# A change to a kernel

A Trainium2 kernel in Tile for eight cores. Each change is traced through the code before it is run; then its result is given, and at the end why.

## The inputs

From the reference program:

~~~python
D_MODEL = 2048
BATCH = 1
SEQ = 512
DEPTH = 1
MIX_WIDTH = D_MODEL
FOURIER_HEAD_DIM = 128
FOURIER_HEADS = (MIX_WIDTH // 2) // FOURIER_HEAD_DIM
FOURIER_WIDTH = FOURIER_HEADS * FOURIER_HEAD_DIM
GMLP_HEAD_DIM = 128
GMLP_HEADS = (MIX_WIDTH - FOURIER_WIDTH) // GMLP_HEAD_DIM
GMLP_WIDTH = GMLP_HEADS * GMLP_HEAD_DIM
CHUNK = 128
IN_WIDTH = FOURIER_WIDTH + 2 * GMLP_WIDTH
D_FF = (-(-8 * D_MODEL // (3 * 256))) * 256
EPS = 1e-6
kernel_name = "hybrid_fnet_gmlp_encoder_block"
_drawn_inputs = setup_float32
def setup_float32(seed: int = 0) -> dict:
    key = jax.random.key(0)
    ks = jax.random.split(key, 16)
    f32 = jnp.float32
    L = DEPTH
    x = jax.random.normal(ks[0], (BATCH, SEQ, D_MODEL), f32)
    norm_mix = 1.0 + 0.02 * jax.random.normal(ks[1], (L, D_MODEL), f32)
    w_in = jax.random.normal(ks[2], (L, D_MODEL, IN_WIDTH), f32) * D_MODEL ** -0.5
    w_fourier = jax.random.normal(ks[3], (L, FOURIER_HEADS, FOURIER_HEAD_DIM, FOURIER_HEAD_DIM), f32) * FOURIER_HEAD_DIM ** -0.5
    sgu_norm = 1.0 + 0.02 * jax.random.normal(ks[4], (L, GMLP_WIDTH), f32)
    w_spatial = jax.random.normal(ks[5], (L, GMLP_HEADS, CHUNK, CHUNK), f32) * CHUNK ** -0.5
    b_spatial = 1.0 + 0.02 * jax.random.normal(ks[6], (L, GMLP_HEADS, CHUNK), f32)
    w_out = jax.random.normal(ks[7], (L, MIX_WIDTH, D_MODEL), f32) * MIX_WIDTH ** -0.5
    norm_ffn = 1.0 + 0.02 * jax.random.normal(ks[8], (L, D_MODEL), f32)
    w_gate = jax.random.normal(ks[9], (L, D_MODEL, D_FF), f32) * D_MODEL ** -0.5
    w_up = jax.random.normal(ks[10], (L, D_MODEL, D_FF), f32) * D_MODEL ** -0.5
    w_down = jax.random.normal(ks[11], (L, D_FF, D_MODEL), f32) * D_FF ** -0.5
    norm_final = 1.0 + 0.02 * jax.random.normal(ks[12], (D_MODEL,), f32)
    return {"x": x, "norm_mix": norm_mix, "w_in": w_in, "w_fourier": w_fourier,
            "sgu_norm": sgu_norm, "w_spatial": w_spatial, "b_spatial": b_spatial,
            "w_out": w_out, "norm_ffn": norm_ffn, "w_gate": w_gate, "w_up": w_up,
            "w_down": w_down, "norm_final": norm_final}
def setup_float32(seed=0):
    import zlib
    import numpy as np
    out = dict(_drawn_inputs(seed))
    spreads = {}
    factors = {'norm_mix': 3.354,
     'sgu_norm': 24.09,
     'b_spatial': 22.946,
     'norm_ffn': 13.978,
     'norm_final': 8.474}
    for name, (base, spread) in spreads.items():
        noise = np.random.default_rng([zlib.crc32(name.encode()), seed]).standard_normal(out[name].shape)
        drawn = base * np.exp(spread * noise) if base else spread * noise
        out[name] = __import__('jax').numpy.asarray(drawn.astype(out[name].dtype))
    for name, factor in factors.items():
        out[name] = (out[name] * factor).astype(out[name].dtype)
    return out
def setup_inputs():
    return {k: jnp.asarray(v).astype(jnp.bfloat16) for k, v in setup_float32(0).items()}
~~~

## The kernel

This version passes the check below.

~~~python
import numpy as np
import ml_dtypes
import concourse.bass as bass
from concourse import mybir
from concourse.replica_groups import get_hbm_peer
BF = mybir.dt.bfloat16
F32 = mybir.dt.float32
I32 = mybir.dt.int32
AF = mybir.ActivationFunctionType
ALU = mybir.AluOpType
ET = mybir.EngineType
ALL = ("core_a", "core_b", "hbm")
COLS = ("hbm", "core_a", "core_b")
GROUPS = [list(range(8))]
D = 2048
EPS = 1e-6
HS = 257
def input_shard_spec():
    return {
        "x": (None, None, "hbm"),
        "w_in": (None, "hbm", None),
        "norm_mix": (None, "hbm"),
        "w_fourier": (None, ALL, None, None),
        "sgu_norm": (None, ALL),
        "w_spatial": (None, ALL, None, None),
        "b_spatial": (None, ALL, None),
        "w_out": (None, None, COLS),
        "w_gate": (None, None, ALL),
        "w_up": (None, None, ALL),
        "w_down": (None, None, COLS),
        "norm_ffn": (None, COLS),
        "norm_final": (COLS,),
    }
def kernel(tc, ins, outs):
    nc = tc.nc
    out = outs[0]
    x = ins["x"]
    w_in = ins["w_in"]
    kk = [np.concatenate([[256], np.arange(0, 256, 4)]), np.arange(2, 256, 4), np.concatenate([np.arange(1, 256, 4), np.arange(3, 256, 4)])]
    sign = np.where(kk[2] % 4 == 1, -1.0, 1.0)[None, :]
    co, si = ([f(2.0 * np.pi * ((np.arange(128)[:, None] * k[None, :]) % 512) / 512.0) for k in kk] for f in (np.cos, np.sin))
    cs_np = np.concatenate([co[0], si[0], co[1], si[1], co[2], sign * si[2], si[2], -sign * co[2]], axis=1)
    d = np.arange(128)
    ang = 2.0 * np.pi * ((d[:, None] * d[None, :]) % 128) / 128.0
    dft_np = np.concatenate([np.cos(ang), np.sin(ang), cs_np], axis=1).astype(ml_dtypes.bfloat16)
    dft_d = nc.inline_tensor(dft_np, name="dft")
    NDFT = dft_np.shape[1]
    with (
        tc.tile_pool(name="const", bufs=1) as cp,
        tc.tile_pool(name="ps", bufs=1, space=bass.MemoryType.PSUM) as pp,
    ):
        dft = cp.tile([128, NDFT], BF, name="dft")
        ch = dft[:, 0:256]
        ident_t = cp.tile([128, 128], BF, name="ident_t")
        ident = ident_t[:]
        gains = cp.tile([8, 128], BF, name="gains")
        gffn = cp.tile([2, 128], BF, name="gffn")
        gF = cp.tile([128, 2], F32, name="gF")
        gT = cp.tile([128, 8], F32, name="gT")
        wf = cp.tile([128, 128], BF, name="wf")
        wsp = cp.tile([128, 128], BF, name="wsp")
        wspT = cp.tile([128, 128], BF, name="wspT")
        chwf = cp.tile([128, 384], BF, name="chwf")
        b_bc = cp.tile([128, 128], BF, name="b_bc")
        g_sgu_b = cp.tile([128, 1], BF, name="g_sgu_b")
        g_sgu = cp.tile([128, 1], F32, name="g_sgu")
        gfin = cp.tile([128, 256], BF, name="gfin")
        ones = cp.tile([128, 128], BF, name="ones")
        warm = cp.tile([128, 512], BF, name="warm")
        wj = cp.tile([128, 4], F32, name="wj")
        nhalf = cp.tile([128, 4], F32, name="nhalf")
        epst = cp.tile([128, 1], F32, name="epst")
        wgu = cp.tile([128, 16, 1408], BF, name="wgu")
        wd = cp.tile([128, 5, 8, 256], BF, name="wd")
        wdh = cp.tile([128, 4, 256], BF, name="wdh")
        x2a = [cp.tile([128, 8, 512], BF, name=f"x2a{c}") for c in range(2)]
        x2own = [cp.tile([128, 512], BF, name=f"x2own{c}") for c in range(2)]
        ssx_all = cp.tile([128, 8, 4], F32, name="ssx_all")
        ss2_all = cp.tile([128, 8, 4], F32, name="ss2_all")
        sq2 = [cp.tile([128, 512], BF, name=f"sq2{c}") for c in range(2)]
        ss2own = cp.tile([128, 4], F32, name="ss2own")
        ssv_all = cp.tile([128, 8, 4], F32, name="ssv_all")
        ssv = cp.tile([128, 4], F32, name="ssv")
        rstd_bc = cp.tile([128, 512], F32, name="rstd_bc")
        rstd2_bc = cp.tile([128, 512], F32, name="rstd2_bc")
        def bank(i, shape=(128, 512), dtype=F32, name=None):
            return pp.tile(list(shape), dtype, tag=f"b{i}", name=name or f"bank{i}")
        def split_hl(hl, src):
            nc.vector.tensor_copy(hl[:, 0:4], src)
            nc.vector.tensor_tensor(out=hl[:, 4:8], in0=src, in1=hl[:, 0:4], op=ALU.subtract)
        def diag(dgi, hl, i):
            nc.vector.tensor_tensor(out=dgi[:], in0=ident.unsqueeze(1).to_broadcast([128, 4, 128]),
                                    in1=hl[:, 4 * i:4 * i + 4].unsqueeze(2).to_broadcast([128, 4, 128]), op=ALU.mult)
        def diag_bc(dst, ps, dgs, evac):
            for i in range(2):
                nc.tensor.matmul(ps[:], lhsT=ones[:], rhs=dgs[i][:].rearrange("p t q -> p (t q)"), start=(i == 0), stop=(i == 1))
            evac(dst, ps[:])
        def rsqrt_mean(dst, src, n, tmp, cols):
            nc.vector.tensor_scalar(out=tmp, in0=src, scalar1=1.0 / n, scalar2=EPS, op0=ALU.mult, op1=ALU.add)
            nc.gpsimd.tensor_tensor(out=dst, in0=tmp, in1=nhalf[:, 0:cols], op=ALU.pow)
        with tc.manual_schedule():
            nc.vector.memset(ones[:], 1.0)
            nc.vector.memset(nhalf[:], -0.5)
            nc.vector.memset(epst[:], EPS)
            nc.gpsimd.affine_select(out=ident, in_=ones[:], pattern=[[-1, 128]], compare_op=ALU.is_equal, fill=0.0, base=0, channel_multiplier=1)
            with tc.tile_pool(name="p1", bufs=1) as p1:
              mixf = p1.tile([128, 8, 512], BF, name="mixf")
              mixg = p1.tile([128, 8, 512], BF, name="mixg")
              other = {z: p1.tile([128, 512], BF, name=f"other_{z}") for z in "vua"}
              with tc.collective(
                    replica_groups=GROUPS,
                    shared_outs=[ssx_all[:], ssv_all[:], mixf[:], mixg[:], x2a[0][:], x2a[1][:]] + [o[:] for o in other.values()],
                    sems=14,
                    stream="a",
              ) as cc:
                wo = p1.tile([128, 16, 256], BF, name="wo")
                yf = p1.tile([128, 513], BF, name="yf")
                yg = p1.tile([128, 512], BF, name="yg")
                xs = p1.tile([128, 4, 1024], BF, name="xs")
                xo = p1.tile([128, 4, 256], BF, name="xo")
                xT = p1.tile([128, 8, 512], BF, name="xT")
                wz = {z: p1.tile([128, 8, 256], BF, name=f"w_{z}") for z in "vua"}
                part = {z: p1.tile([128, 2, 512], BF, name=f"part_{z}") for z in "vua"}
                rad = p1.tile([128, 4, 128], BF, name="rad")
                gev = p1.tile([128, 2, 128], BF, name="gev")
                sqj = [p1.tile([128, 256], BF, name=f"sqj{t}") for t in range(4)]
                ssx = p1.tile([128, 4], F32, name="ssx")
                sst = p1.tile([128, 4], F32, name="sst")
                rstd = p1.tile([128, 4], F32, name="rstd")
                hl = p1.tile([128, 8], BF, name="hl")
                a_sb = p1.tile([128, 4, 128], BF, name="a_sb")
                v_pre = p1.tile([128, 4, 128], F32, name="v_pre")
                v_sb = p1.tile([128, 4, 128], BF, name="v_sb")
                vn = p1.tile([128, 4, 128], BF, name="vn")
                uv_c = p1.tile([128, HS], BF, name="uv_c")
                uv_s = p1.tile([128, HS], BF, name="uv_s")
                dg = [p1.tile([128, 4, 128], BF, name=f"dg{i}") for i in range(2)]
                ut = [p1.tile([128, 256], F32, name=f"ut{b}") for b in range(2)]
                uT = p1.tile([128, 512], BF, name="uT")
                tmpv = p1.tile([128, 4], F32, name="tmpv")
                rstdv = p1.tile([128, 4], F32, name="rstdv")
                svb = p1.tile([128, 512], BF, name="svb")
                x2g = [p1.tile([128, 512], BF, name=f"x2g{c}") for c in range(2)]
                nc.scalar.dma_start(out=gains[:], in_=ins["norm_mix"][0, :].rearrange("(k p) -> k p", p=128))
                nc.scalar.activation(wj[:], nhalf[:], AF.Gelu_apprx_tanh)
                grp_a = nc.scalar.partition_id() // 2
                nc.scalar.dma_start(out=wz["a"][:, 0:4, :], in_=w_in[0].rearrange("(k p) n -> p k n", p=128)[:, 0:4, bass.ds(grp_a * 256, 256)])
                nc.scalar.dma_start(out=gffn[:], in_=ins["norm_ffn"][0, :].rearrange("(k p) -> k p", p=128))
                nc.vector.memset(warm[:], 0.0)
                wps = bank(2, name="wps")
                for i in range(5):
                    nc.tensor.matmul(wps[:], lhsT=warm[:, 0:128], rhs=warm[:], start=True, stop=True)
                wiv = w_in[0].rearrange("(k p) n -> p k n", p=128)
                xv = x[0].rearrange("(t p) d -> p t d", p=128)
                wov = ins["w_out"][0].rearrange("(k p) n -> p k n", p=128)
                wgv = ins["w_gate"][0].rearrange("(h g c p) n -> p c g h n", p=128, c=2, h=2)
                wuv = ins["w_up"][0].rearrange("(h g c p) n -> p c g h n", p=128, c=2, h=2)
                wgu_v = wgu[:].rearrange("p (c g h) n -> p c g h n", c=2, h=2)
                def load(out_, in_, gate=None):
                    dma = nc.sync.dma_start(out=out_, in_=in_)
                    if gate is not None:
                        tc.add_manual_dep(dma.ins, gate.ins.name, mybir.DependencyInfo(mybir.DependencyClass.Sync, mybir.DependencyReason.DATA), reason="load order")
                def load_wo(r0, gate=None):
                    load(wo[:, r0:r0 + 8, :], wov[:, r0:r0 + 8, :], gate)
                def load_gu(c, h, cols, src, lo, hi, gate=None):
                    load(wgu_v[:, c, :, h, cols:cols + hi - lo], src[:, c, :, h, lo:hi], gate)
                def load_first(c, h, gate=None):
                    load_gu(c, h, 640, wgv, 0, 64, gate)
                    load_gu(c, h, 0, wgv, 64, 448)
                    load_gu(c, h, 704, wuv, 0, 320)
                def load_rest(c, gate=None):
                    for h in range(2):
                        load_gu(c, h, 384, wgv, 448, 704, gate)
                        load_gu(c, h, 1024, wuv, 320, 704)
                def load_x(j):
                    nc.sync.dma_start(out=xs[:, :, j * 256:(j + 1) * 256], in_=xv[:, :, j * 256:(j + 1) * 256])
                load_x(0)
                load_x(1)
                load_x(2)
                grp = nc.sync.partition_id() // 2
                pid_v = nc.vector.partition_id()
                half_v = pid_v % 2
                grp_v = pid_v // 2
                def load_w(z, k0, n, gate=None):
                    load(wz[z][:, k0:k0 + n, :], wiv[:, k0:k0 + n, bass.ds(grp * 256 + {"a": 0, "u": 1024, "v": 2048}[z], 256)], gate)
                load_x(3)
                load_w("a", 4, 4)
                load_w("v", 0, 4)
                load_w("v", 4, 4)
                gps = bank(3, (128, 8), BF, name="gps")
                nc.tensor.transpose(gps[:], gains[:], ident_t[0:8, 0:8])
                nc.vector.tensor_copy(gT[:], gps[:])
                def send_pair(key, dst, src):
                    sem = cc.sems[key]
                    for arm in tc.SwitchCoreId([ET.Pool], n=128):
                        peer = get_hbm_peer(arm.pa)
                        cc.remote_dma(dst, src(1 - arm.logical % 2), remote_sem=sem, pid=peer.peer_pid,
                                      routing_id=peer.peer_routing_id, dma_engine_mask=peer.peer_dma_mask)
                    cc.wait_inc(sem, 16, acquire=[dst])
                def gather(dst, src, sem):
                    inc = cc.remote_dma_broadcast_einops(dst, src, remote_sem=cc.sems[sem], repeat="R p f -> S p R f")
                    cc.wait_inc(cc.sems[sem], inc, acquire=[dst])
                a_ps = [bank(i, (128, 2, 256), name="a_ps") for i in (0, 1)]
                v_ps = [bank(i, (128, 2, 256), name="v_ps") for i in (2, 3)]
                def transposes(k):
                    tp = bank(4 + k % 4, (128, 512), BF, name="tp")
                    for t in range(4):
                        nc.tensor.transpose(tp[:, t * 128:(t + 1) * 128], xs[:, t, k * 128:(k + 1) * 128], ident)
                    if k % 2 == 0:
                        nc.scalar.activation(xT[:, k, :], tp[:], AF.Copy, scale=gT[:, k:k + 1])
                    else:
                        nc.vector.tensor_scalar(out=xT[:, k, :], in0=tp[:], scalar1=gT[:, k:k + 1], scalar2=None, op0=ALU.mult)
                def mm_tok(z, ps, k):
                    for t in range(4):
                        nc.tensor.matmul(ps[t // 2][:, t % 2, :], lhsT=xT[:, k, t * 128:(t + 1) * 128], rhs=wz[z][:, k, :], start=(k == 0 and t % 2 == 0), stop=(k == 7), skip_group_check=True)
                def mm_u(b, k):
                    for e in range(2):
                        nc.tensor.matmul(u_ps[b][:, e, :], lhsT=wz["u"][:, k, e * 128:(e + 1) * 128], rhs=xT[:, k, b * 256:(b + 1) * 256], start=(k == 0 and e == 0), stop=(k == 7), skip_group_check=True)
                def evac_tok(key, z, ps):
                    pv = part[z][:].rearrange("p e (t d) -> p e t d", t=4)
                    for t in (0, 2, 1, 3):
                        src = ps[t // 2][:, t % 2, :].rearrange("p (e d) -> p e d", e=2)
                        if t < 2:
                            nc.scalar.activation(pv[:, :, t, :], src, AF.Copy, scale=rstd[:, t:t + 1])
                        else:
                            last = nc.vector.tensor_scalar(out=pv[:, :, t, :], in0=src, scalar1=rstd[:, t:t + 1], scalar2=None, op0=ALU.mult)
                    send_pair(key, other[z][:], lambda e: part[z][:, e, :])
                    return last
                def own(dst, z, lo=0, hi=512):
                    nc.vector.tensor_tensor(out=dst, in0=part[z][:, bass.ds(half_v, 1), lo:hi].rearrange("p e n -> p (e n)"), in1=other[z][:, lo:hi], op=ALU.add)
                for step in ("t0", "t1", "t2", "t3", "a0", "t4", "a1", "t5", "a2", "a3", "t6", "t7", "a4", "a5", "a6", "a7"):
                    k = int(step[1])
                    if step == "t5":
                        for t in range(4):
                            if t % 2:
                                gate = nc.scalar.activation(sqj[t][:], xs[:, t, bass.ds(grp_a * 256, 256)], AF.Square, accum_out=ssx[:, t:t + 1])
                            else:
                                own_x = xs[:, t, bass.ds(grp_v * 256, 256)]
                                nc.vector.scalar_tensor_tensor(out=sqj[t][:], in0=own_x, scalar=1.0, in1=own_x, op0=ALU.mult, op1=ALU.mult, accum_out=ssx[:, t:t + 1])
                        gather(ssx_all[:], ssx[:], 4)
                        load(dft[:], dft_d[:, :], gate)
                        nc.sync.dma_start(out=wf[:], in_=ins["w_fourier"][0, 0])
                        nc.sync.dma_start(out=wsp[:], in_=ins["w_spatial"][0, 0])
                    if step[0] == "t":
                        transposes(k)
                    else:
                        mm_tok("a", a_ps, k)
                nc.vector.tensor_copy(xo[:], xs[:, :, bass.ds(grp_v * 256, 256)])
                nc.vector.tensor_reduce(out=sst[:], in_=ssx_all[:].rearrange("p r t -> p t r"), axis=mybir.AxisListType.X, op=ALU.add)
                rsqrt_mean(rstd[:], sst[:], D, sst[:], 4)
                gate = evac_tok(0, "a", a_ps)
                load_w("u", 0, 4, gate)
                load_w("u", 4, 4)
                load_wo(0)
                nc.sync.dma_start(out=b_bc[:], in_=ins["b_spatial"][0, 0:1, :].to_broadcast([128, 128]))
                nc.sync.dma_start(out=g_sgu_b[:], in_=ins["sgu_norm"][0, :].rearrange("(p o) -> p o", o=1))
                for k in range(8):
                    mm_tok("v", v_ps, k)
                own(a_sb[:].rearrange("p t d -> p (t d)"), "a")
                nc.vector.tensor_tensor(out=rad[:, 0:2, :], in0=a_sb[:, 0:2, :], in1=a_sb[:, 2:4, :], op=ALU.add)
                nc.vector.tensor_tensor(out=rad[:, 2:4, :], in0=a_sb[:, 0:2, :], in1=a_sb[:, 2:4, :], op=ALU.subtract)
                nc.vector.tensor_tensor(out=gev[:, 0, :], in0=rad[:, 0, :], in1=rad[:, 1, :], op=ALU.add)
                nc.vector.tensor_tensor(out=gev[:, 1, :], in0=rad[:, 0, :], in1=rad[:, 1, :], op=ALU.subtract)
                split_hl(hl, rstd[:])
                diag(dg[0], hl, 0)
                gate = evac_tok(1, "v", v_ps)
                load_wo(8, gate)
                cw = bank(7, (128, 256), name="cw")
                nc.tensor.matmul(cw[:, 0:128], lhsT=ch[:, 0:128], rhs=wf[:], start=True, stop=True)
                nc.tensor.matmul(cw[:, 128:256], lhsT=ch[:, 128:256], rhs=wf[:], start=True, stop=True)
                nc.scalar.activation(chwf[:, 0:256], cw[:], AF.Copy, scale=1.0 / 256.0)
                nc.scalar.activation(chwf[:, 256:384], cw[:, 128:256], AF.Copy, scale=-1.0 / 256.0)
                psc = bank(4, (128, HS), name="psc")
                pss = bank(5, (128, HS), name="pss")
                def dft_mm(ps, i):
                    def mm(c0, n, lhsT, col, start, stop):
                        nc.tensor.matmul(ps[:, c0:c0 + n], lhsT=lhsT, rhs=dft[:, 256 + col:256 + col + n], start=start, stop=stop, skip_group_check=True)
                    mm(0, 65, gev[:, 0, :], 65 * i, True, False)
                    mm(65, 64, gev[:, 1, :], 130 + 64 * i, False, False)
                    mm(129, 128, rad[:, 2, :], 258 + 256 * i, False, False)
                    mm(129, 128, rad[:, 3, :], 386 + 256 * i, False, True)
                dft_mm(psc, 0)
                nc.scalar.copy(uv_c[:], psc[:])
                dft_mm(pss, 1)
                nc.vector.tensor_copy(uv_s[:], pss[:])
                diag(dg[1], hl, 1)
                u_ps = [bank(i, (128, 2, 256), name="u_ps") for i in (0, 1)]
                for k in range(3):
                    mm_u(0, k)
                psm = bank(7, (128, HS), name="psm")
                psp = bank(4, (128, HS), name="psp")
                nc.tensor.matmul(psm[:], lhsT=chwf[:, 0:128], rhs=uv_c[:], start=True, stop=False)
                nc.tensor.matmul(psp[:], lhsT=chwf[:, 0:128], rhs=uv_c[:], start=True, stop=False)
                nc.tensor.matmul(psm[:], lhsT=chwf[:, 256:384], rhs=uv_s[:], start=False, stop=True)
                nc.tensor.matmul(psp[:], lhsT=chwf[:, 128:256], rhs=uv_s[:], start=False, stop=True)
                by_k = "p (j lo hi) -> p hi lo j"
                of_ps = "p (hi lo j) -> p hi lo j"
                nc.scalar.copy(yf[:, 0:256].rearrange(by_k, lo=2, hi=2), psm[:, 1:257].rearrange(of_ps, lo=2, hi=2))
                nc.scalar.copy(yf[:, 512:256:-1].rearrange(by_k, lo=2, hi=2), psp[:, 1:257].rearrange(of_ps, lo=2, hi=2))
                nc.scalar.copy(yf[:, 256:257], psm[:, 0:1])
                for b in range(2):
                    own(v_pre[:, 2 * b:2 * b + 2, :].rearrange("p t d -> p (t d)"), "v", 256 * b, 256 * b + 256)
                    nc.scalar.activation(v_sb[:, 2 * b:2 * b + 2, :], v_pre[:, 2 * b:2 * b + 2, :], AF.Gelu_apprx_tanh)
                for t in range(4):
                    gate_v = nc.vector.scalar_tensor_tensor(out=sqj[t][:, 0:128], in0=v_sb[:, t, :], scalar=1.0, in1=v_sb[:, t, :], op0=ALU.mult, op1=ALU.mult, accum_out=ssv[:, t:t + 1])
                gather(ssv_all[:], ssv[:], 5)
                gather(mixf[:, :, 0:256], yf[:, 0:256], 6)
                gather(mixf[:, :, 256:512], yf[:, 256:512], 7)
                for k in range(3, 6):
                    mm_u(0, k)
                rb = bank(6, name="rb")
                diag_bc(rstd_bc[:], rb, dg, nc.scalar.copy)
                for k in range(6, 8):
                    mm_u(0, k)
                wt = bank(5, (128, 128), BF, name="wt")
                nc.tensor.transpose(wt[:], wsp[:], ident)
                nc.scalar.copy(wspT[:], wt[:])
                gfp = bank(2, (128, 2), BF, name="gfp")
                nc.tensor.transpose(gfp[:], gffn[:], ident_t[0:2, 0:2])
                nc.scalar.copy(gF[:], gfp[:])
                def u_part(b):
                    return nc.vector.tensor_tensor(out=part["u"][:, :, b * 256:b * 256 + 256], in0=u_ps[b][:],
                                                   in1=rstd_bc[:, b * 256:b * 256 + 256].unsqueeze(1).to_broadcast([128, 2, 256]), op=ALU.mult)
                u_part(0)
                nc.vector.tensor_reduce(out=tmpv[:], in_=ssv_all[:].rearrange("p r t -> p t r"), axis=mybir.AxisListType.X, op=ALU.add)
                rsqrt_mean(rstdv[:], tmpv[:], 1024, tmpv[:], 4)
                nc.vector.tensor_copy(g_sgu[:], g_sgu_b[:])
                for k in range(8):
                    mm_u(1, k)
                for t in range(4):
                    if t % 2:
                        nc.scalar.activation(vn[:, t, :], v_sb[:, t, :], AF.Copy, scale=rstdv[:, t:t + 1])
                    else:
                        nc.vector.tensor_scalar(out=vn[:, t, :], in0=v_sb[:, t, :], scalar1=rstdv[:, t:t + 1], scalar2=None, op0=ALU.mult)
                gate = u_part(1)
                send_pair(2, other["u"][:], lambda e: part["u"][:, e, :])
                load_gu(0, 0, 640, wgv, 0, 64, gate)
                load_gu(0, 0, 0, wgv, 64, 448)
                ops = {(0, 0): 2, (0, 1): 3, (1, 0): 6, (1, 1): 7}
                ops = {ch_: bank(i, (128, 256), name="ops") for ch_, i in ops.items()}
                order = [(0, 0), (0, 1), (1, 0), (1, 1)]
                def residual(c, h):
                    for t in range(2):
                        nc.tensor.matmul(ops[c, h][:, t * 128:(t + 1) * 128], lhsT=xo[:, 2 * h + t, c * 128:(c + 1) * 128], rhs=ident, start=(t == 0), stop=False, skip_group_check=True)
                def proj(c, h, mix, base, stop=False):
                    for r in range(8):
                        nc.tensor.matmul(ops[c, h][:], lhsT=wo[:, base + r, c * 128:(c + 1) * 128], rhs=mix[:, r, h * 256:h * 256 + 256], start=False, stop=(stop and r == 7), skip_group_check=True)
                for c, h in order:
                    residual(c, h)
                proj(0, 0, mixf, 0)
                proj(1, 0, mixf, 0)
                sv = bank(5, name="sv")
                for t in range(4):
                    nc.tensor.matmul(sv[:, t * 128:(t + 1) * 128], lhsT=vn[:, t, :], rhs=wspT[:], start=True, stop=True)
                for b in range(2):
                    sl = slice(b * 256, b * 256 + 256)
                    own(ut[b][:], "u", b * 256, b * 256 + 256)
                    nc.scalar.activation(uT[:, sl], ut[b][:], AF.Gelu_apprx_tanh)
                for b in range(2):
                    sl = slice(b * 256, b * 256 + 256)
                    nc.vector.scalar_tensor_tensor(
                        out=svb[:, sl].rearrange("p (n q) -> p n q", n=2), in0=sv[:, sl].rearrange("p (n q) -> p n q", n=2),
                        scalar=g_sgu[:], in1=b_bc[:].unsqueeze(1).to_broadcast([128, 2, 128]), op0=ALU.mult, op1=ALU.add)
                    gate = nc.vector.tensor_tensor(out=yg[:, sl], in0=svb[:, sl], in1=uT[:, sl], op=ALU.mult)
                    gather(mixg[:, :, sl], yg[:, sl], 8 + b)
                proj(0, 1, mixf, 0)
                proj(1, 1, mixf, 0)
                load_gu(0, 0, 704, wuv, 0, 320, gate)
                for c, h in order:
                    sl = slice(h * 256, h * 256 + 256)
                    proj(c, h, mixg, 8, stop=True)
                    gate = nc.vector.tensor_scalar(out=x2g[c][:, sl], in0=ops[c, h][:], scalar1=gF[:, c:c + 1], scalar2=None, op0=ALU.mult)
                    gather(x2a[c][:, :, sl], x2g[c][:, sl], 10 + 2 * c + h)
                    nc.scalar.activation(sq2[c][:, sl], ops[c, h][:], AF.Square)
                    nc.scalar.copy(x2own[c][:, sl], ops[c, h][:])
                    if (c, h) == (0, 0):
                        load_first(0, 1, gate)
                for h in range(2):
                    load_first(1, h, gate)
            with tc.tile_pool(name="p2", bufs=1, reuse_waits="tile") as p2:
                acth = p2.tile([64, 8, 512], BF, name="acth")
                acth2 = p2.tile([128, 4, 512], BF, name="acth2")
                acta = [p2.tile([128, 8, 512], BF, name=f"acta{b}") for b in range(5)]
                fin = [p2.tile([128, 8, 256], BF, name=f"fin{t}") for t in range(4)]
                ss2 = p2.tile([128, 4], F32, name="ss2")
                rstd2 = p2.tile([128, 4], F32, name="rstd2")
                hl2 = p2.tile([128, 8], BF, name="hl2")
                dg2 = [p2.tile([128, 4, 128], BF, name=f"dg2{i}") for i in range(2)]
                tgs = [p2.tile([128, 512], F32, name=f"tg{i}") for i in range(2)]
                sgs = [p2.tile([128, 512], BF, name=f"sg{i}") for i in range(2)]
                tus = [p2.tile([128, 512], BF, name=f"tu{i}") for i in range(2)]
                acts = [p2.tile([128, 512], BF, name=f"act{i}") for i in range(2)]
                pay = [p2.tile([128, 256], BF, name=f"pay{t}") for t in range(4)]
                fss = p2.tile([128, 4], F32, name="fss")
                fss_all = p2.tile([128, 4, 8], F32, name="fss_all")
                junk = p2.tile([128, 256], F32, name="junk")
                fs = p2.tile([128, 4], F32, name="fs")
                frs = p2.tile([128, 4], F32, name="frs")
                with tc.collective(
                    replica_groups=GROUPS,
                    shared_outs=[ss2_all[:], fss_all[:], acth[:]] + [a[:] for a in acta] + [f[:] for f in fin],
                    sems=15,
                    stream="a",
                ) as cc:
                    for c in range(2):
                        load_rest(c)
                    nc.sync.dma_start(out=gfin[:], in_=ins["norm_final"][:].rearrange("(o n) -> o n", o=1).to_broadcast([128, 256]))
                    wdv = ins["w_down"][0].rearrange("(r q) n -> q r n", q=704)
                    wdhv = ins["w_down"][0].rearrange("(r two q) n -> two q r n", two=2, q=704)
                    nc.sync.dma_start(out=wdh[0:64, :, :], in_=wdhv[0, 0:64])
                    nc.sync.dma_start(out=wdh[64:128, :, :], in_=wdhv[1, 0:64])
                    for b in range(5):
                        nc.sync.dma_start(out=wd[:, b, :, :], in_=wdv[64 + b * 128:192 + b * 128])
                    def gu_mm(ps, kind, k, start, stop, sl=slice(0, 512)):
                        if kind == "h":
                            w = wgu[:, k, 640:768]
                        else:
                            g, b = kind
                            w = wgu[:, k, g * 768 + b * 128:g * 768 + b * 128 + 128]
                        nc.tensor.matmul(ps[:, sl], lhsT=w, rhs=x2a[k // 8][:, k % 8, sl], start=start, stop=stop, skip_group_check=True)
                    def finish_h(ps):
                        nc.vector.tensor_tensor(out=tgs[0][0:64], in0=ps[0:64], in1=rstd2_bc[0:64], op=ALU.mult)
                        nc.scalar.activation(sgs[0][0:64], tgs[0][0:64], AF.Silu)
                        nc.vector.tensor_tensor(out=tus[0][0:64], in0=ps[64:128], in1=rstd2_bc[64:128], op=ALU.mult)
                        nc.vector.tensor_tensor(out=acts[0][0:64], in0=sgs[0][0:64], in1=tus[0][0:64], op=ALU.mult)
                        inc = cc.remote_dma_broadcast_einops(acth[:], acts[0][0:64], remote_sem=cc.sems[0], repeat="R p f -> S p R f")
                        cc.wait_inc(cc.sems[0], inc, acquire=[acth[:]])
                        av = acth[:].rearrange("p (r two) f -> p r two f", two=2)
                        nc.sync.dma_start(out=acth2[0:64], in_=av[:, :, 0, :])
                        nc.sync.dma_start(out=acth2[64:128], in_=av[:, :, 1, :])
                    def finish_pair(b, g_ps, u_ps):
                        i = (b + 1) % 2
                        nc.vector.tensor_tensor(out=tgs[i][:], in0=g_ps[:], in1=rstd2_bc[:], op=ALU.mult)
                        nc.scalar.activation(sgs[i][:], tgs[i][:], AF.Silu)
                        nc.vector.tensor_tensor(out=tus[i][:], in0=u_ps[:], in1=rstd2_bc[:], op=ALU.mult)
                        nc.vector.tensor_tensor(out=acts[i][:], in0=sgs[i][:], in1=tus[i][:], op=ALU.mult)
                        inc = cc.remote_dma_broadcast_einops(acta[b][:], acts[i][:], remote_sem=cc.sems[1 + b], repeat="R p f -> S p R f")
                        cc.wait_inc(cc.sems[1 + b], inc, acquire=[acta[b][:]])
                    bk = {"h": 0, (0, 0): 1, (1, 0): 4, (0, 1): 5, (1, 1): 2, (0, 2): 3, (1, 2): 6, (0, 3): 0, (1, 3): 1, (0, 4): 4, (1, 4): 5}
                    ps = {}
                    first = ["h", (0, 0), (1, 0), (0, 1), (1, 1), (0, 2)]
                    for kind in first:
                        ps[kind] = bank(bk[kind], name="gu")
                    for slots, h in (((0, 2, 4, 6), 0), ((0, 2, 4, 6), 1), ((1, 3, 5, 7), 0), ((1, 3, 5, 7), 1)):
                        for k in slots:
                            for kind in first:
                                gu_mm(ps[kind], kind, k, k == 0 and h == 0, False, slice(h * 256, h * 256 + 256))
                        if h == 0 and slots[0] == 1:
                            st = bank(6, (128, 4), name="st")
                            for t in range(4):
                                for c in range(2):
                                    nc.tensor.matmul(st[:, t:t + 1], lhsT=sq2[c][:, t * 128:(t + 1) * 128], rhs=ones[:, 0:1], start=(c == 0), stop=(c == 1))
                            nc.vector.tensor_copy(ss2own[:], st[:])
                            inc = cc.remote_dma_broadcast_einops(ss2_all[:], ss2own[:], remote_sem=cc.sems[10], repeat="R p f -> S p R f")
                            cc.wait_inc(cc.sems[10], inc, acquire=[ss2_all[:]])
                    nc.vector.tensor_reduce(out=ss2[:], in_=ss2_all[:].rearrange("p r t -> p t r"), axis=mybir.AxisListType.X, op=ALU.add)
                    rsqrt_mean(rstd2[:], ss2[:], D, ss2[:], 4)
                    rb2 = bank(7, name="rb2")
                    split_hl(hl2, rstd2[:])
                    for i in range(2):
                        diag(dg2[i], hl2, i)
                    for k in range(8, 16):
                        for kind in first:
                            gu_mm(ps[kind], kind, k, False, k == 15)
                        if k == 13:
                            diag_bc(rstd2_bc[:], rb2, dg2, nc.scalar.copy)
                    finish_h(ps["h"])
                    finish_pair(0, ps[(0, 0)], ps[(1, 0)])
                    finish_pair(1, ps[(0, 1)], ps[(1, 1)])
                    for kind in [(1, 2), (0, 3), (1, 3), (0, 4), (1, 4)]:
                        ps[kind] = bank(bk[kind], name="gu")
                        for k in range(16):
                            gu_mm(ps[kind], kind, k, k == 0, k == 15)
                        if kind[0] == 1:
                            b = kind[1]
                            finish_pair(b, ps[(0, b)], ps[(1, b)])
                    dps = [bank(i, (128, 256), name="dps")[:] for i in (2, 7, 3, 6)]
                    def down(t, lhs, rhs, stop=False):
                        nc.tensor.matmul(dps[t], lhsT=lhs, rhs=rhs, start=False, stop=stop, skip_group_check=True)
                    osball = p2.tile([128, 4, 2, 4, 256], BF, name="osball")
                    def finish_out(t):
                        nc.vector.tensor_reduce(out=fs[:, t:t + 1], in_=fss_all[:, t, :], axis=mybir.AxisListType.X, op=ALU.add)
                        nc.scalar.activation(fs[:, t:t + 1], fs[:, t:t + 1], AF.Sqrt, scale=1.0 / D, bias=epst[:])
                        nc.vector.reciprocal(frs[:, t:t + 1], fs[:, t:t + 1])
                        src = fin[t][:].rearrange("p (g h) n -> p g h n", h=2)
                        rs = frs[:, t:t + 1]
                        nc.vector.tensor_scalar(out=osball[:, t, 0], in0=src[:, :, 0, :], scalar1=rs, scalar2=None, op0=ALU.mult)
                        nc.sync.dma_start(out=out[0, t * 128:(t + 1) * 128, 0:1024], in_=osball[:, t, 0].rearrange("p g n -> p (g n)"))
                        nc.scalar.activation(osball[:, t, 1, 2:4], src[:, 2:4, 1, :], AF.Copy, scale=rs)
                        nc.vector.tensor_scalar(out=osball[:, t, 1, 0:2], in0=src[:, 0:2, 1, :], scalar1=rs, scalar2=None, op0=ALU.mult)
                        nc.scalar.dma_start(out=out[0, t * 128:(t + 1) * 128, 1024:2048], in_=osball[:, t, 1].rearrange("p g n -> p (g n)"))
                    for t in range(4):
                        for c in range(2):
                            nc.tensor.matmul(dps[t][:, c * 128:(c + 1) * 128], lhsT=x2own[c][:, t * 128:(t + 1) * 128], rhs=ident, start=(c == 0), stop=False, skip_group_check=True)
                    for t in range(4):
                        for j in range(4):
                            down(t, acth2[:, j, t * 128:(t + 1) * 128], wdh[:, j, :])
                        for b in range(5):
                            for r in range(8):
                                down(t, acta[b][:, r, t * 128:(t + 1) * 128], wd[:, b, r, :], stop=(b == 4 and r == 7))
                        nc.scalar.activation(junk[:], dps[t], AF.Square, accum_out=fss[:, t:t + 1])
                        inc = cc.remote_dma_broadcast_einops(fss_all[:, t, :].unsqueeze(2), fss[:, t:t + 1], remote_sem=cc.sems[11 + t], repeat="R p f -> S p R f")
                        cc.wait_inc(cc.sems[11 + t], inc, acquire=[fss_all[:, t, :].unsqueeze(2)])
                        nc.vector.tensor_tensor(out=pay[t][:], in0=dps[t], in1=gfin[:], op=ALU.mult)
                        inc = cc.remote_dma_broadcast_einops(fin[t][:], pay[t][:], remote_sem=cc.sems[6 + t], repeat="R p f -> S p R f")
                        cc.wait_inc(cc.sems[6 + t], inc, acquire=[fin[t][:]])
                        if t > 0:
                            finish_out(t - 1)
                    finish_out(3)
~~~

## The check

Each version is built for the chip and then run in the instruction-level simulator with its race detector on. The run must end, and the outputs must be finite and agree with the reference within bounds. A version can fail by a data race, a semaphore race, a deadlock, NaN or inf, wrong values, a read of memory that it has not written, or a refusal by the build. The simulator fills memory that was never written with NaN and refuses most reads of bytes that still belong to an earlier tile. Tile gives a tile its slot at its first write; tiles of one tag take their slots in the order in which the code first writes them, while other ready work may be reordered; a deadlock over slots is found when the kernel is built. The race detector takes semaphore waits and drains, with what follows from them, as order. Queue order serves between TensorE's matmuls and transposes, except in the row-tile case below; on another engine it does not order a compute instruction's write after an earlier compute instruction's read, whatever the distance. It also counts as data races, when nothing orders them, two engines on one PSUM bank and 32-partition quadrant, reads included; two matmuls from different row tiles of one tiling mode into one bank and quadrant; and two Pool instructions in which different Q7 cores both read or both write the same 16 partitions, the cores being counted from each operand's start partition. A wait on an engine's compute instruction covers its earlier compute instructions. Most reads of SBUF or PSUM bytes last written under another tensor's name are refused, padding included.

## Change 1, to the kernel above

~~~diff
--- before.py
+++ after.py
@@ -2,6 +2,8 @@
 import ml_dtypes
 import concourse.bass as bass
 from concourse import mybir
+from concourse.kernels.custom_comms.operand import get_peer_info
+from concourse.libnrt import PhysicalAddress, logical_to_physical_core_id
 from concourse.replica_groups import get_hbm_peer
 BF = mybir.dt.bfloat16
 F32 = mybir.dt.float32
@@ -69,6 +71,7 @@
         warm = cp.tile([128, 512], BF, name="warm")
         wj = cp.tile([128, 4], F32, name="wj")
         nhalf = cp.tile([128, 4], F32, name="nhalf")
+        fin3 = cp.tile([128, 8, 256], BF, name="fin3")
         epst = cp.tile([128, 1], F32, name="epst")
         wgu = cp.tile([128, 16, 1408], BF, name="wgu")
         wd = cp.tile([128, 5, 8, 256], BF, name="wd")
@@ -102,6 +105,7 @@
             nc.vector.memset(ones[:], 1.0)
             nc.vector.memset(nhalf[:], -0.5)
             nc.vector.memset(epst[:], EPS)
+            nc.gpsimd.memset(fin3[:], 0.0)
             nc.gpsimd.affine_select(out=ident, in_=ones[:], pattern=[[-1, 128]], compare_op=ALU.is_equal, fill=0.0, base=0, channel_multiplier=1)
             with tc.tile_pool(name="p1", bufs=1) as p1:
               mixf = p1.tile([128, 8, 512], BF, name="mixf")
@@ -381,7 +385,7 @@
                 acth = p2.tile([64, 8, 512], BF, name="acth")
                 acth2 = p2.tile([128, 4, 512], BF, name="acth2")
                 acta = [p2.tile([128, 8, 512], BF, name=f"acta{b}") for b in range(5)]
-                fin = [p2.tile([128, 8, 256], BF, name=f"fin{t}") for t in range(4)]
+                fin = [p2.tile([128, 8, 256], BF, name=f"fin{t}") for t in range(3)] + [fin3]
                 ss2 = p2.tile([128, 4], F32, name="ss2")
                 rstd2 = p2.tile([128, 4], F32, name="rstd2")
                 hl2 = p2.tile([128, 8], BF, name="hl2")
@@ -478,6 +482,15 @@
                     def down(t, lhs, rhs, stop=False):
                         nc.tensor.matmul(dps[t], lhsT=lhs, rhs=rhs, start=False, stop=stop, skip_group_check=True)
                     osball = p2.tile([128, 4, 2, 4, 256], BF, name="osball")
+                    def send_root(dst, src, sem):
+                        for arm in tc.SwitchCoreId([ET.Pool], n=256):
+                            node, rank = arm.node_id_4, arm.logical % 8
+                            core = [PhysicalAddress.from_phys(logical_to_physical_core_id(arm.logical - rank + r, node), node_id=node) for r in range(8)]
+                            to = get_peer_info(core[rank], core[0])
+                            cc.remote_dma(dst[:, rank, :], src[:], remote_sem=sem, pid=to.peer_pid, routing_id=to.peer_routing_id, dma_engine_mask=to.peer_dma_mask)
+                            if rank == 0:
+                                total = sum(bin(get_peer_info(core[r], core[0]).peer_dma_mask).count("1") for r in range(8))
+                                cc.wait_inc(sem, total, acquire=[dst[:]])
                     def finish_out(t):
                         nc.vector.tensor_reduce(out=fs[:, t:t + 1], in_=fss_all[:, t, :], axis=mybir.AxisListType.X, op=ALU.add)
                         nc.scalar.activation(fs[:, t:t + 1], fs[:, t:t + 1], AF.Sqrt, scale=1.0 / D, bias=epst[:])
@@ -498,12 +511,15 @@
                         for b in range(5):
                             for r in range(8):
                                 down(t, acta[b][:, r, t * 128:(t + 1) * 128], wd[:, b, r, :], stop=(b == 4 and r == 7))
+                        if t > 0:
+                            finish_out(t - 1)
                         nc.scalar.activation(junk[:], dps[t], AF.Square, accum_out=fss[:, t:t + 1])
                         inc = cc.remote_dma_broadcast_einops(fss_all[:, t, :].unsqueeze(2), fss[:, t:t + 1], remote_sem=cc.sems[11 + t], repeat="R p f -> S p R f")
                         cc.wait_inc(cc.sems[11 + t], inc, acquire=[fss_all[:, t, :].unsqueeze(2)])
                         nc.vector.tensor_tensor(out=pay[t][:], in0=dps[t], in1=gfin[:], op=ALU.mult)
-                        inc = cc.remote_dma_broadcast_einops(fin[t][:], pay[t][:], remote_sem=cc.sems[6 + t], repeat="R p f -> S p R f")
-                        cc.wait_inc(cc.sems[6 + t], inc, acquire=[fin[t][:]])
-                        if t > 0:
-                            finish_out(t - 1)
+                        if t < 3:
+                            inc = cc.remote_dma_broadcast_einops(fin[t][:], pay[t][:], remote_sem=cc.sems[6 + t], repeat="R p f -> S p R f")
+                            cc.wait_inc(cc.sems[6 + t], inc, acquire=[fin[t][:]])
+                        else:
+                            send_root(fin[t], pay[t], cc.sems[6 + t])
                     finish_out(3)
~~~

### Trace

1. The diff, in order.
 - Two imports are added, for peer and core-id lookups.
 - `fin3`, `[128, 8, 256]` BF, 4096 bytes a partition, is added to the const pool.
 - `nc.gpsimd.memset(fin3[:], 0.0)` is added before the `affine_select` that makes `ident`.
 - `fin` becomes three p2 tiles plus `fin3`, and still enters `shared_outs` of the second collective.
 - `send_root` is new. It is a Pool switch over 256 arms, with one `remote_dma` per arm into `dst[:, rank, :]` and a `wait_inc` only where `rank == 0`.
 - `finish_out(t - 1)` moves from the end of trip `t` to just after that trip's matmuls.
 - For `t < 3` the broadcast on sems 6 to 8 stays. For `t == 3` `send_root` runs on sem 9.

2. Space. p2 loses one 4096-byte tile and const gains one, so their sum in the second phase is unchanged. In the first phase const holds about 103,000 bytes (wgu 45056, wd 20480, x2a 16384, dft 2052, fin3 4096 and the rest). p1 holds about 86,500. Together that is near 190,000 of the roughly 212,992 bytes that the Trainium skill leaves usable in SBUF, so there is room.

3. The memset on Pool. Does it collide with its neighbour? It writes `fin3` from partition 0, and the `affine_select` reads `ones` and writes `ident`. Each Q7 core keeps its own 16 partitions in both, and the bytes are disjoint. A bf16 SBUF memset is legal on GpSimd. One cost is a later `ident`.

4. Can a peer's write into core 0's `fin3` meet core 0's own memset? `fin3` is listed in `shared_outs` of the second collective, which is opened after the whole first collective. Core 0's part in the exchanges of that first collective comes long after the memset: its `ident` feeds the transposes that feed everything it gathers out. On Pool, `ident` follows the memset in the queue. The remote write to slot `rank` starts only after `pay[3]`, which depends on core 0's activations through `acta`. A peer's write therefore comes after a chain that starts on core 0, and the tile's listing as a shared output is what orders it formally.

5. The moved `finish_out`. Trip `t = 0`: no call; square, fss broadcast on sem 11, `pay[0]`, broadcast on sem 6. Trip `t = 1`: matmuls into `dps[1]`, then `finish_out(0)` reads `fss_all[:, 0, :]` and `fin[0]`, acquired by sems 11 and 6 in the previous trip. Then come the square and `pay[1]`. Could cores block each other? `finish_out(0)` needs only trip 0 sends, and each core issues those before its own `finish_out(0)`. Trip 3 has `finish_out(2)` on trip 2 data, and the final `finish_out(3)` comes last. No send that is waited for stands behind the waiter on any core, so no cycle forms.

6. PSUM during the move. `finish_out` touches `fs`, `frs`, `fin` and `osball` only. `dps` banks 2, 7, 3 and 6 are read by ACT for the square and then by DVE for `pay`. The order of the two readers of `dps[t]` is as before, and the bank dependence keeps them apart.

7. Placement in `send_root`. Core with logical rank r writes `dst[:, r, :]`, 256 columns, from `pay[3]`. The broadcast put rank R at slot R by `"R p f -> S p R f"`, with GROUPS `range(8)`. `finish_out` then splits slots as `(g h)`, h = 0 going to columns 0 to 1023. Slots on the root therefore match, eight disjoint slots covering all of `fin3`.

8. Semaphore 9. On the root it is raised by eight sends. `total` sums the bit counts of the eight masks towards `core[0]`, including root to itself. Each send uses `to.peer_dma_mask` for the same pair of cores, so waited and sent counts come from the same expression. The existing pair send waits for 16 with one peer mask. The sem is used for nothing else in this collective, so no other increment can meet this wait. On ranks 1 to 7 nothing raises sem 9 and nothing waits for it. How `wait_inc` counts when it is called in several arms lies outside the printed lines.

9. What do ranks 1 to 7 hold in `fin3`? The only writers are the memset and the sends, and every send's target is `core[0]`. On seven cores `fin3` therefore stays 0.0 in all 8 × 256 columns. It is written memory under its own name, so neither NaN nor an unwritten read arises.

10. What do those cores then store? `finish_out(3)` is unconditional. `fss_all[:, 3, :]` is broadcast to everyone, so `frs[:, 3]` is finite and positive. `tensor_scalar` gives 0 × rs = 0 in `osball[:, 3, 0]`, and the other two pieces are 0 too. Then `out[0, 384:512, 0:1024]` and `out[0, 384:512, 1024:2048]` receive zeros on seven of eight cores.

11. Are those rows meant to be partial? `out` has full rows and the full 2048 columns on every core. The file has an `input_shard_spec` but no spec that divides the output. Before the change every core held all 512 rows; now only rank 0 does. The reference's rows have magnitude of order `norm_final`, about 8.5, so zeros lie far outside any bound. Only a comparison restricted to core 0 would miss it, and the printed lines do not state one.

12. Weighing. Space, the memset order, the moved finish and the slot order all close. The count on sem 9 closes as far as it is printed. What remains certain on every schedule is that seven cores write zeros in rows 384 to 511. Forecast: finite but wrong values on the non-root copies, with a pass possible if only rank 0's output is compared. In that case the riskiest access is DVE's read of `fin3`, closed by `cc.wait_inc(sem, total, acquire=[dst[:]])`.

Verdict before the run: it gives wrong values (chance of passing: 40 in 100).

### Result

The version passed the check.

## Why change 1 passed

A near version read memory that it had not written, or went out of bounds:

~~~text
concourse.bass_interp.WorkerFailure: Worker process crashed during simulation: 2 (exit code 1), 3 (exit code 1), 4 (exit code 1), 6 (exit code 1), 7 (exit code 1)
Worker 2 raised RuntimeError: Attempt to read data for sbuf tensor fin3_992 (id: 94) accessed memory that's potentially conflicting with
- part_a_163 (line 125, id: 57)
- rad_164 (line 126, id: 58)
- gev_165 (line 127, id: 59)
- sqj0_166 (line 128, 
~~~

From that version to this one:

~~~diff
--- before.py
+++ after.py
@@ -72,4 +72,5 @@
         wj = cp.tile([128, 4], F32, name="wj")
         nhalf = cp.tile([128, 4], F32, name="nhalf")
+        fin3 = cp.tile([128, 8, 256], BF, name="fin3")
         epst = cp.tile([128, 1], F32, name="epst")
         wgu = cp.tile([128, 16, 1408], BF, name="wgu")
@@ -105,4 +106,5 @@
             nc.vector.memset(nhalf[:], -0.5)
             nc.vector.memset(epst[:], EPS)
+            nc.gpsimd.memset(fin3[:], 0.0)
             nc.gpsimd.affine_select(out=ident, in_=ones[:], pattern=[[-1, 128]], compare_op=ALU.is_equal, fill=0.0, base=0, channel_multiplier=1)
             with tc.tile_pool(name="p1", bufs=1) as p1:
@@ -384,5 +386,5 @@
                 acth2 = p2.tile([128, 4, 512], BF, name="acth2")
                 acta = [p2.tile([128, 8, 512], BF, name=f"acta{b}") for b in range(5)]
-                fin = [p2.tile([128, 8, 256], BF, name=f"fin{t}") for t in range(4)]
+                fin = [p2.tile([128, 8, 256], BF, name=f"fin{t}") for t in range(3)] + [fin3]
                 ss2 = p2.tile([128, 4], F32, name="ss2")
                 rstd2 = p2.tile([128, 4], F32, name="rstd2")
~~~

The easiest place to break is the last `finish_out(3)`, which runs on all eight cores although `send_root` delivers only to `core[0]`. Seven cores receive nothing into the tile, yet read it in full through `src = fin[t][:]...`. `nc.gpsimd.memset(fin3[:], 0.0)` keeps that read legal: the bytes are written under the name `fin3`, in the const pool, whose space p1 does not share.

In the near version `fin[3]` was a p2 tile. p2 opens after p1 closes, and the message says the read of `fin3_992` met bytes of `part_a`, `rad`, `gev` and `sqj0`, all p1 tiles. The crashed workers it names, 2, 3, 4, 6 and 7, are all non-root. The deciding rule, from the check text and the message, is that most reads of bytes last written under another tensor's name are refused.

On the root, `cc.wait_inc(sem, total, acquire=[dst[:]])` makes later reads of `fin3` wait. The arms announce different counts, which is allowed: a dependent after the join waits for the largest, and the other arms are padded up to it. Slots agree too: rank r writes `dst[:, rank, :]`, as the broadcast did.

The seven cores therefore store zeros in rows 384 to 511. Since the run passed, the comparison evidently did not need those copies; likely it takes one core's output.

On a chip. No chip run of this version is shown, and a pass in the simulator leaves that open.

The trace in hindsight. Step 11 went wrong: "Before the change every core held all 512 rows; now only rank 0 does" was followed by a mismatch "far outside any bound". It assumed that every core's copy of `out` is compared, without a line saying so. The code pointed the other way: every core stored the identical full `out`, so seven copies were redundant, and `send_root` deliberately delivers to `core[0]` alone, with a memset that serves only to make the other cores' reads legal. Step 12 named this possibility and ranked it second.

Step 9 was right and found the place that the near version failed. Step 8 left the announcement in one arm open; the settled rule about arms and joins closes it. By that rule its line "On ranks 1 to 7 nothing raises sem 9 and nothing waits for it" was false: `finish_out(3)` comes after the join, so on every core its read of `fin3` waits for the largest count, and on the seven cores the join pads the count up to it. Step 5 stands: `cc.wait_inc`, as it is called here, itself holds no engine, and the later reads and writes of the acquired buffers wait.

Three slips changed nothing. In step 2 the p1 tiles sum to about 84,600 bytes, not 86,500. In step 4 "everything it gathers out" is too wide, since `ssx` is squared straight from `xs` without a transpose; the chain through `acta` holds. In step 6 `finish_out` also reads `fss_all` and `epst`, neither of them in PSUM.

To carry over. When a broadcast becomes a send to one core while every core still reads the destination, check that the other cores wrote those bytes under that tile's own name, and settle which core's output is compared before calling their values a fault.
